# A change to a kernel

A Trainium2 kernel in raw Bass. Each change is traced through the code before it is run; then its result is given, and at the end why.

## The inputs

From the reference program:

~~~python
D_MODEL = 2048
BATCH = 1
SEQ = 256
DEPTH = 1
MEM_LEN = 256
MEM_HEADS = 4
MEM_HEAD_DIM = D_MODEL // MEM_HEADS
BLOCK_Q = 128
SB_HEADS = 8
SB_HEAD_DIM = D_MODEL // 16
SB_WIDTH = SB_HEADS * SB_HEAD_DIM
DIFF_HEADS = 8
DIFF_V_DIM = D_MODEL // 16
DIFF_QK_DIM = DIFF_V_DIM // 2
DIFF_Q_WIDTH = DIFF_HEADS * 2 * DIFF_QK_DIM
DIFF_WIDTH = DIFF_HEADS * DIFF_V_DIM
MIX_WIDTH = SB_WIDTH + DIFF_WIDTH
IN_SPLITS = (SB_WIDTH, SB_WIDTH, SB_WIDTH, DIFF_Q_WIDTH, DIFF_Q_WIDTH, DIFF_WIDTH)
IN_WIDTH = sum(IN_SPLITS)
ROPE_DIM = DIFF_QK_DIM // 4
ROPE_THETA = 500000.0
PEER_HEADS = 8
N_KEYS = 128
N_EXPERTS = N_KEYS * N_KEYS
PEER_TOPK = 16
PEER_QUERY_DIM = 256
PEER_HALF = PEER_QUERY_DIM // 2
PEER_TOKEN_BLOCK = 128
LN_EPS = 1e-5
RMS_EPS = 1e-6
DEEPNORM_ALPHA = (2 * DEPTH) ** 0.25
DEEPNORM_BETA = (8 * DEPTH) ** -0.25
kernel_name = "hybrid_stickbreak_diffattn_peer_deepnorm"
_drawn_inputs = setup_inputs
def setup_inputs(seed: int = 0) -> dict:
    key = jax.random.key(seed)
    ks = jax.random.split(key, 24)
    f32 = jnp.float32
    beta = DEEPNORM_BETA
    nrm = lambda k, shape: jax.random.normal(k, shape, dtype=f32)
    col_scale = jnp.concatenate([jnp.ones((2 * SB_WIDTH,), f32), beta * jnp.ones((SB_WIDTH,), f32),
                                 jnp.ones((2 * DIFF_Q_WIDTH,), f32), beta * jnp.ones((DIFF_WIDTH,), f32)])
    mkv_scale = jnp.concatenate([jnp.ones((D_MODEL,), f32), beta * jnp.ones((D_MODEL,), f32)])
    return {
        "x": nrm(ks[0], (BATCH, SEQ, D_MODEL)),
        "mem": nrm(ks[1], (BATCH, MEM_LEN, D_MODEL)),
        "w_in": nrm(ks[2], (DEPTH, D_MODEL, IN_WIDTH)) * (D_MODEL ** -0.5) * col_scale,
        "sb_norm_gain": 1.0 + 0.02 * nrm(ks[3], (DEPTH, SB_HEADS, SB_HEAD_DIM)),
        "df_lambda": 0.1 * nrm(ks[4], (DEPTH, 4, DIFF_QK_DIM)),
        "df_subln_gain": 1.0 + 0.02 * nrm(ks[5], (DEPTH, DIFF_V_DIM)),
        "w_o": nrm(ks[6], (DEPTH, MIX_WIDTH, D_MODEL)) * (MIX_WIDTH ** -0.5) * beta,
        "ln1_gain": 1.0 + 0.02 * nrm(ks[7], (DEPTH, D_MODEL)),
        "ln1_bias": 0.02 * nrm(ks[8], (DEPTH, D_MODEL)),
        "w_mq": nrm(ks[9], (DEPTH, D_MODEL, D_MODEL)) * (D_MODEL ** -0.5),
        "w_mkv": nrm(ks[10], (DEPTH, D_MODEL, 2 * D_MODEL)) * (D_MODEL ** -0.5) * mkv_scale,
        "w_mo": nrm(ks[11], (DEPTH, D_MODEL, D_MODEL)) * (D_MODEL ** -0.5) * beta,
        "ln2_gain": 1.0 + 0.02 * nrm(ks[12], (DEPTH, D_MODEL)),
        "ln2_bias": 0.02 * nrm(ks[13], (DEPTH, D_MODEL)),
        "w_pq": nrm(ks[14], (DEPTH, D_MODEL, PEER_HEADS * PEER_QUERY_DIM)) * (D_MODEL ** -0.5),
        "peer_sub_keys": nrm(ks[15], (DEPTH, 2, N_KEYS, PEER_HALF)) * (PEER_HALF ** -0.5),
        "peer_u": nrm(ks[16], (DEPTH, N_EXPERTS, D_MODEL)) * (D_MODEL ** -0.5),
        "peer_v": nrm(ks[17], (DEPTH, N_EXPERTS, D_MODEL)) * beta,
        "ln3_gain": 1.0 + 0.02 * nrm(ks[18], (DEPTH, D_MODEL)),
        "ln3_bias": 0.02 * nrm(ks[19], (DEPTH, D_MODEL)),
    }
def setup_inputs(seed=0):
    import zlib
    import numpy as np
    out = dict(_drawn_inputs(seed))
    spreads = {}
    factors = {'df_lambda': 3.234,
     'ln3_gain': 23.036,
     'ln3_bias': 23.541,
     'df_subln_gain': 2.676,
     'sb_norm_gain': 2.927}
    for name, (base, spread) in spreads.items():
        noise = np.random.default_rng([zlib.crc32(name.encode()), seed]).standard_normal(out[name].shape)
        drawn = base * np.exp(spread * noise) if base else spread * noise
        out[name] = __import__('jax').numpy.asarray(drawn.astype(out[name].dtype))
    for name, factor in factors.items():
        out[name] = (out[name] * factor).astype(out[name].dtype)
    return out
~~~

## The kernel

This version passes the check below. Parts that the changes do not touch are left out, as marked.

~~~python
import math
from collections import namedtuple
from contextlib import ExitStack
import concourse.bass as bass
from concourse import mybir
F32 = mybir.dt.float32
F32R = mybir.dt.float32r
U32 = mybir.dt.uint32
ALU = mybir.AluOpType
ACT = mybir.ActivationFunctionType
AX_X = mybir.AxisListType.X
P = 128
BANK = 512
# ... lines 14 to 18 left out
ALPHA = 2.0 ** 0.25
class Steps:
    def __init__(self, eng, sem):
        self.eng, self.sem, self.base, self.n = eng, sem, 0, 0
    def did(self, ins):
        ins.then_inc(self.sem, 1)
        self.n += 1
    def wait(self, but=0):
        self.eng.wait_ge(self.sem, self.base + self.n - but)
    def enter(self, i, per):
        self.start, self.per = self.base + self.n, per
        self.base, self.n = self.start + i * per, 0
    def leave(self, times):
        assert self.n == self.per, (self.n, self.per)
        self.base, self.n = self.start + times * self.per, 0
def layer_program(nc, x, mem, w_in, sb_gain, df_lambda, df_gain, w_o, ln1_g, ln1_b, w_mq, w_mkv,
                  w_mo, ln2_g, ln2_b, w_pq, sub_keys, peer_u, peer_v, ln3_g, ln3_b, rope, out):
    D = x.shape[2]
    NT = x.shape[1] // P
    T = NT * P
    KB = D // P
    SK = 2
    NS = KB // SK
    NP = D // BANK
# ... lines 43 to 51 left out
    SB_SCALE, DF_SCALE, M_SCALE = DH ** -0.5, QD ** -0.5, (D // MH) ** -0.5
# ... lines 53 to 57 left out
    x2_dram = nc.dram_tensor("x2_scratch", (P, NT * D), F32, kind="Internal").ap()
# ... lines 59 to 61 left out
    with ExitStack() as ctx:
        def sb(name, cols, dt=F32):
            return ctx.enter_context(nc.sbuf_tensor(name, [P, cols], dt))
        def sem(name):
            return ctx.enter_context(nc.semaphore(name))
        RC = NT * D
        RAW, SPLIT = 8, 4
        SC = SK * BANK
        base = -(-nc.sbuf_base // 32) * 32
        TEMPS = 5632
        MASKS = 3 * P + T
        arena = sb("arena", 7 * RC + (RAW + 2 * SPLIT) * SC + TEMPS + MASKS + SBW)
        def at(name, col, cols, dt=F32):
            return nc.alloc_sbuf_tensor_at(name, [P, cols], dt, offset=base + 4 * col)
        RING = (RAW + 2 * SPLIT) * SC
        HOME = {n: RING + s * RC for s, n in enumerate((2, 4, 6, 0, 1, 3, 5))}
        TA = RING + 7 * RC
        r0, r1, r2, r3, r4, r5, r6 = [at(f"region{n}", HOME[n], RC) for n in range(7)]
        p0, p1, p3, p4 = [at(f"parts{n}", HOME[n], RC, F32R) for n in (0, 1, 3, 4)]
        ring = at("weight_ring", 0, RING)
        ta = at("temps", TA, TEMPS)
# ... lines 83 to 87 left out
        before, neg_after, neg_ones = [masks[:, n * P:(n + 1) * P] for n in range(3)]
# ... lines 89 to 102 left out
        x1T = coT = x2T = parts(p1, p3)
# ... lines 104 to 106 left out
        z1 = rows(r0)
        x1 = rows(r2)
        df_qk = rows(r3)
        gain_b, bias_b = r4[:, 0:D], r4[:, D:2 * D]
        x_in, mkT, x2 = rows(r5), blocks(r5), rows(r5)
        mem_in, mv, key_scores = rows(r6), rows(r6), rows(r6)
        def slots(r, n, first=0):
# ... lines 114 to 120 left out
        SPREAD = SEARCHES - EARLY - DENSE
        NATIVE = 6 * DENSE
        PER = 18
        PICKED = 16
        GROUPED = P // PICKED
        ET = T - PICKED
# ... lines 127 to 136 left out
        xw = r0
        E = at("experts", 0, NKEY * ET)
# ... lines 139 to 152 left out
        def by_mixed(a):
            return a.rearrange("p (h k q s) -> p h k q s", h=2, q=4, s=32)
        def mixed_parts(q):
            return [(slice((2 * q + n) * T, (2 * q + n + 1) * T), 2 * (q % 2) + n) for n in range(2)]
# ... lines 157 to 161 left out
        small = sb("small", 128)
# ... lines 163 to 172 left out
        k_st = ta[:, 0:512]
        df_st = ta[:, 512:1536].rearrange("p (t q c) -> p t q c", t=NT, q=2)
        ZC = 3 * P
        e_z = [ta[:, 1536 + n * ZC:1536 + (n + 1) * ZC] for n in range(2)]
        sp_z = [ta[:, 2304 + n * ZC:2304 + (n + 1) * ZC] for n in range(2)]
        sb_n = ta[:, 1536:2048].rearrange("p (b c) -> p b c", b=4)
        dfT = [ta[:, 3072 + n * 512:3584 + n * 512] for n in range(2)]
        pT = [ta[:, 3072 + n * 512:3072 + n * 512 + ZC] for n in range(2)]
# ... lines 181 to 187 stand in the diff
        keys_in = ta[:, 0:2 * NKEY]
        Temps = namedtuple("Temps", "sc left cand cand_left hot hot_v val ixf ijf picked top idxf gsum ntop ix pos ij")
        def search_temps(r, c):
            def f(first, cols):
                return r[:, c + first:c + first + cols]
# ... lines 193 to 207 left out
        stats = small[:, 65:113].rearrange("p (t q c) -> p t q c", t=NT, c=6)
        mvar = small[:, 113:117].rearrange("p (t c) -> p t c", t=NT)
        veps, rstd = small[:, 117:119], small[:, 119:121]
        ps = ctx.enter_context(nc.psum_tensor("ps", [P, 8, BANK], F32))
        def bank(b, n=1):
            return ps[:, b:b + n, :].rearrange("p b c -> p (b c)")
        x_landed = [sem(f"x_landed{q}") for q in range(NP)]
        mem_landed, small_landed = sem("mem_landed"), sem("small_landed")
        w_landed = [sem(f"w_landed{s}") for s in range(RAW)]
        hi_ready, lo_ready, w_used = sem("hi_ready"), sem("lo_ready"), sem("w_used")
# ... lines 218 to 224 stand in the diff
        z_ready, dfT_ready, dfT_copied = sem("z_ready"), sem("dfT_ready"), sem("dfT_copied")
        e_ready, sp_ready = sem("e_ready"), sem("sp_ready")
        s_ready, stick_ready = sem("s_ready"), sem("stick_ready")
        smax_ready, p_ready, wexp_in, wexp_out = sem("smax_ready"), sem("p_ready"), sem("wexp_in"), sem("wexp_out")
# ... lines 229 to 233 left out
        var_ready, rstd_ready, x_ready = sem("var_ready"), sem("rstd_ready"), sem("x_ready")
# ... lines 235 to 256 left out
        PS = 2 * NS
# ... lines 258 to 260 left out
        MQ0 = WO0 + NP // 2
        MO0 = MQ0 + NP // 2
        PQ0 = MO0 + NP // 2
        BODIES = SBH // 2
        CREDIT = 2
# ... lines 266 to 269 left out
        def _(sp):
            def load_x(qs):
                for q in qs:
                    cols = slice(q * BANK, (q + 1) * BANK)
                    sp.dma_start(x_in[:, :, cols], x_rows[:, :, cols]).then_inc(x_landed[q], 16)
            def load_pair(w, i, pair, first=False):
                for j in range(PS):
                    if not (first and j < RAW):
                        sp.wait_ge(lo_ready, pair * PS + (j + 1 - RAW))
                    cols = w[0][:, bass.ds(i * 2 * BANK + (j // NS) * BANK, BANK)]
                    src = cols.rearrange("(s k p) n -> s p k n", s=NS, p=P)[j % NS]
                    dst = raw[j % RAW].rearrange("p (k n) -> p k n", k=SK)
                    sp.dma_start(dst, src).then_inc(w_landed[j % RAW], 16)
# ... lines 283 to 286 left out
            sp.dma_start(mem_in, mem_rows).then_inc(mem_landed, 16)
            with sp.Fori(1, IN_PAIRS) as i:
                load_pair(w_in, i, i)
            for w, first_pair in ((w_mkv, MKV0), (w_o, WO0), (w_mq, MQ0), (w_mo, MO0)):
                with sp.Fori(0, w.shape[2] // (2 * BANK)) as i:
                    load_pair(w, i, i + first_pair)
            def load_query_weights(pair, js):
                rows_of = w_pq[0].rearrange("(m q k s) n -> m q s k n", m=2, q=4, k=KB // 2)
                for j in js:
                    sp.wait_ge(lo_ready, (PQ0 + pair) * PS + (j + 1 - RAW))
                    m, k = j % NS // 4, SK * (j % 4)
                    cols = slice((2 * pair + j // NS) * BANK, (2 * pair + j // NS + 1) * BANK)
                    for q in range(4):
# ... lines 300 to 306 stand in the diff
                sp.dma_start(dst, by_mixed(x2[P - PICKED:P, 1, :])[:, c // 4, :, c % 4]).then_inc(spilled, 16)
            load_query_weights(0, range(12, PS))
            load_query_weights(1, range(PS))
            def load_u(i, h, slot):
                src = peer_u[0][bass.ds(i * P, P), h * (D // 2):(h + 1) * (D // 2)]
                src = src.rearrange("(c r) (q x) -> q r c x", c=4, q=4)
                for q in range(4):
                    dst = u_raw[slot][32 * q:32 * q + 32, :].rearrange("p (c x) -> p c x", c=4)
                    sp.dma_start(dst, src[q]).then_inc(u_landed[slot], 16)
            sp.wait_ge(spilled, 16 * 9)
            sp.wait_ge(turned, 32)
            for u in range(US):
                load_u(u // 2, u % 2, u)
            for u in range(US, 8):
                sp.wait_ge(u_turned, u - US + 1)
                load_u(u // 2, u % 2, u % US)
            with sp.Fori(0, (UNITS - 8) // 6 - 0) as n:
                for k in range(6):
                    u = 8 + k
                    sp.wait_ge(u_turned, n * 6 + (u - US + 1))
                    load_u(n * 3 + u // 2, u % 2, u % US)
            for u in range(8 + (UNITS - 8) // 6 * 6, UNITS):
                sp.wait_ge(u_turned, u - US + 1)
                load_u(u // 2, u % 2, u % US)
            def load_gates(i, b):
                sp.dma_start(g_ring[b][:, 0:ET], gates_by_expert[bass.ds(i * P, P), 0:ET]).then_inc(g_landed[b], 16)
            def load_v(i, b, first=False):
                for n in range(2):
                    if first and b == 0:
                        sp.wait_ge(u_turned, UNITS - n)
                    elif not first:
                        sp.wait_ge(v_lo_ready, i * 4 + (2 * n + 2 - 8))
                    sp.dma_start(v_raw[2 * b + n], peer_v[0][bass.ds(i * NKEY, NKEY), n * HALF:(n + 1) * HALF])\
                        .then_inc(v_landed[2 * b + n], 16)
            sp.wait_ge(g_added, NT * PH * TOPK * 16)
# ... lines 342 to 345 left out
            with sp.Fori(1, NKEY // 2) as i:
                for b in range(2):
                    sp.wait_ge(e_scaled, i * 2 + (b - 1))
                    load_gates(i * 2 + b, b)
                    load_v(i * 2 + b, b)
            for n in range(2 * NT):
                t, cols = n // 2, slice(n % 2 * D // 2, (n % 2 + 1) * D // 2)
                sp.wait_ge(y_ready, n + 1)
                sp.dma_start(out_rows[:, t, cols], y_out[:, t, cols]).then_inc(y_stored, 16)
            sp.wait_ge(y_stored, 16 * 2 * NT)
        @block.tensor
        def _(pe):
            def turn(src, group, nth):
                if nth >= 4:
                    pe.wait_ge(turned_taken, nth - 3)
                for k in (2 * group, 2 * group + 1):
                    for t in range(NT):
                        c = (k % 2) * T + t * P
                        m = nc.tensor.transpose(ps[:, 4 + nth % 4, c:c + P], src[:, t, k * P:(k + 1) * P], ident[:, :])
                m.then_inc(turned, 1)
            def slices(kind, js, pair, acts, par, spare):
                b0 = 2 * par
                for j in js:
                    if j % NS == 0:
                        pe.wait_ge(proj_taken, pair * 2 + j // NS + CREDIT - spare)
                    pe.wait_ge(lo_ready, pair * PS + j + 1)
                    hi, lo = w_hi[j % SPLIT], w_lo[j % SPLIT]
                    for k in range(SK):
                        kk = j % NS * SK + k
                        a_hi, a_lo = acts[0][kk], acts[1][kk]
                        first, last = kk == 0, kk == KB - 1
                        if kind == "rows":
                            for t in range(NT):
                                for n, (a, w) in enumerate(((a_hi, hi), (a_hi, lo), (a_lo, hi))):
                                    m = nc.tensor.matmul(ps[:, b0 + t, :], a[:, t * P:(t + 1) * P],
                                                         w[:, k * BANK:(k + 1) * BANK],
                                                         start=first and n == 0, stop=last and n == 2)
                        else:
                            for nb in range(4):
                                for n, (a, w) in enumerate(((a_hi, hi), (a_lo, hi), (a_hi, lo))):
                                    m = nc.tensor.matmul(ps[:, b0 + nb // 2, (nb % 2) * T:(nb % 2 + 1) * T],
                                                         w[:, k * BANK + nb * P:k * BANK + (nb + 1) * P], a,
                                                         start=first and nb % 2 == 0 and n == 0,
                                                         stop=last and nb % 2 == 1 and n == 2,
                                                         skip_group_check=True)
                    m.then_inc(w_used, 1)
            def panel(kind, s, pair, acts):
                slices(kind, range(s * NS, (s + 1) * NS), pair, acts, s, 1)
            def section(kind, first_pair, pairs, acts):
                with pe.Fori(first_pair, first_pair + pairs) as pair:
                    for s in range(2):
                        panel(kind, s, pair, acts)
            def rest_of_pair(pair, acts):
                slices("cols", range(4, NS), pair, acts, 0, 1)
                panel("cols", 1, pair, acts)
# ... lines 401 to 417 left out
            def attention_body(b, kind):
# ... lines 419 to 470 left out
                for hh in range(2):
                    pe.wait_ge(pT_copied, b * 2 + hh + 1 + CREDIT)
# ... lines 473 to 480 left out
                pe.wait_ge(o_normed, b * 2 + 1 + CREDIT)
# ... lines 482 to 484 left out
                slices(kind, range(12, 16), pair, memT, 0, 0)
                pe.wait_ge(o_normed, b * 2 + 2 + CREDIT)
# ... lines 487 to 489 left out
            with pe.Fori(0, BODIES // 2) as b:
                attention_body(b, "cols")
            with pe.Fori(BODIES // 2, BODIES) as b:
                attention_body(b, "rows")
# ... lines 494 to 511 stand in the diff
                for t in range(NT):
                    for kb in range(MB):
                        m = nc.tensor.matmul(ps[:, 4 + h, t * T:(t + 1) * T], cqT[:, h * MB + kb, t * P:(t + 1) * P],
                                             mkT[:, h * MB + kb, :], start=kb == 0, stop=kb == MB - 1)
# ... lines 516 to 533 left out
                m.then_inc(co_ready, 1)
            pe.wait_ge(co_copied, KB // 2)
            section("rows", MO0, NP // 2, coT)
            pe.wait_ge(keys_landed, 16)
            for n in range(2):
# ... lines 539 to 545 stand in the diff
                for t in range(NT):
                    for n in range(4):
                        m = nc.tensor.matmul(ps[:, 4 + 2 * s + t, n * P:(n + 1) * P], pq_st[s][:, n, t * P:(t + 1) * P],
# ... lines 549 to 555 stand in the diff
                key_products(pair, 1)
            def native_unit(i, h, slot, b):
                pe.wait_ge(u_turned, i * 2 + (h + 1))
                for k in range(KB // 2):
                    kk = h * (KB // 2) + k
                    m = nc.tensor.matmul(ps[:, b, 0:ET], u_t[slot][:, k * P:(k + 1) * P], xw[:, kk * T:kk * T + ET],
                                         start=kk == 0, stop=kk == KB - 1)
# ... lines 563 to 586 left out
            done = NATIVE // 2 + SPREAD * PER // 2
# ... lines 588 to 632 left out
        def _(act):
# ... lines 634 to 639 left out
            act.sem_inc(proj_taken, CREDIT)
            act.sem_inc(ks_copied, CREDIT)
            act.sem_inc(oT_copied, CREDIT)
            act.sem_inc(gelu_ready, HELD)
            act.sem_inc(pT_copied, CREDIT)
            def copy_turned(dst, nth, groups):
                for g in groups:
# ... lines 647 to 661 stand in the diff
                    if isinstance(pair, int) and nth > QUERY_LOADS:
                        act.wait_ge(w_landed[j % RAW], QUERY_LOADS * 16 + (nth - QUERY_LOADS) * 64)
                    else:
                        act.wait_ge(w_landed[j % RAW], nth * 16)
                    if not start:
                        act.wait_ge(w_used, pair * PS + (j + 1 - SPLIT))
                    nc.scalar.activation(w_hi[j % SPLIT], raw[j % RAW], ACT.Copy).then_inc(hi_ready, 1)
            def take(kind, dst, col, pair, s, b0):
                act.wait_ge(w_used, pair * PS + (s + 1) * NS)
                if kind == "rows":
                    nc.scalar.activation(dst[:, :, bass.ds(col, BANK)], ps[:, b0:b0 + 2, :],
# ... lines 673 to 681 stand in the diff
                with act.Fori(0, pairs) as i:
                    split_pair(i + first_pair,
                               lambda s: take(kind, dst, (i * 2 + s) * width, i + first_pair, s, 2 * s))
            for n in range(2):
                copy_turned(p0, 0, range(4 * n, 4 * n + 4))
                split_hi(0, range(2 * n, 2 * n + 2), start=True)
            act.wait_ge(roped, 1)
            nc.scalar.activation(lam_e, lam_s, ACT.Exp).then_inc(roped, 1)
            section("cols", r1, 0, 2, 2 * BANK)
# ... lines 691 to 694 left out
            def attention_body(b, kind):
                for hh in range(2):
                    act.wait_ge(dfT_ready, b * 2 + hh + 1)
                    nc.scalar.activation(dfT[hh], ps[:, 4 + hh, :], ACT.Copy).then_inc(dfT_copied, 1)
                pair = b + MKV0
                for hh in range(2):
                    act.wait_ge(z_ready, b * 2 + hh + 1)
                    for dst, src, func, scale in ((e_z[hh], ps[:, 2 + hh, 0:ZC], ACT.Copy, SB_SCALE),
                                                  (sp_z[hh], e_z[hh], ACT.Abs, 1.0), (sp_z[hh], sp_z[hh], ACT.Exp, -1.0)):
                        steps.did(nc.scalar.activation(dst, src, func, scale=scale))
                        steps.wait()
                    nc.scalar.activation(sp_z[hh], sp_z[hh], ACT.Ln, bias=1.0).then_inc(e_ready, 1)
                    split_hi(pair, (4 + 2 * hh, 5 + 2 * hh))
                act.wait_ge(smax_ready, b + 1)
                for hh in range(2):
                    for st in range(2):
# ... lines 711 to 713 left out
                        m = nc.scalar.activation(s_t1[hh][:, st, :], s_t1[hh][:, st, :], ACT.Exp,
                                                 bias=nmx[:, 4 + n:5 + n], scale=DF_SCALE,
# ... lines 716 to 720 left out
                dst, width = (r5, 2 * BANK) if kind == "cols" else (mv, BANK)
# ... lines 722 to 730 left out
                for hh in range(2):
                    act.wait_ge(pT_ready, b * 2 + hh + 1)
                    nc.scalar.activation(pT[hh], ps[:, 4 + hh, 0:ZC], ACT.Copy).then_inc(pT_copied, 1)
# ... lines 734 to 740 left out
                nc.scalar.activation(p1[:, bass.ds(b * 2 * T, 2 * T)], ps[:, 2, :], ACT.Copy).then_inc(oT_hi, 1)
                split_hi(pair, range(16, 19))
                take(kind, dst, i * 2 * width + width, pair, 1, 0)
                split_hi(pair, [19])
                act.wait_ge(oT_ready, b * 2 + 2)
                nc.scalar.activation(p1[:, bass.ds(b * 2 * T + SBH * T, 2 * T)], ps[:, 7, :],
                                     ACT.Copy).then_inc(oT_hi, 1)
            act.preload_act_table_set("natural_log_exp_and_others")
            for first, kind in ((0, "cols"), (BODIES // 2, "rows")):
                with act.Fori(first, first + BODIES // 2) as b:
                    steps.enter(b - first if first else b, 6)
                    attention_body(b, kind)
# ... lines 753 to 760 stand in the diff
                    n = 2 * h + t
                    m = nc.scalar.activation(c_p[:, h, t, :], ps[:, 4 + h, t * T:(t + 1) * T], ACT.Exp,
                                             bias=nmx[:, n:n + 1], scale=M_SCALE, accum_out=dsum[:, n:n + 1])
                m.then_inc(cp_ready, 1)
            for h in range(MH):
                act.wait_ge(cT_ready, h + 1)
                nc.scalar.activation(c_pT[:, h, :, :], ps[:, h, :].rearrange("p (m q) -> p m q", m=NT),
                                     ACT.Copy).then_inc(cT_copied, 1)
            for g in range(KB // 2):
                act.wait_ge(co_ready, g + 1)
                nc.scalar.activation(p1[:, g * 2 * T:(g + 1) * 2 * T], ps[:, 4 + g % 4, :], ACT.Copy)\
                    .then_inc(co_hi, 1)
            for pair in range(MO0, MO0 + NP // 2):
# ... lines 774 to 780 stand in the diff
            def gate_exps(n, tk):
                act.wait_ge(top_ready, n + 1)
                nc.scalar.activation(tk.ntop, tk.top[:, 0:1], ACT.Copy, scale=-1.0).then_inc(ntop_ready, 1)
                act.wait_ge(ntop_ready, n + 1)
                nc.scalar.activation(tk.top, tk.top, ACT.Exp, bias=tk.ntop, accum_out=tk.gsum).then_inc(gexp_ready, 1)
            def gate_shares(n, tk):
                act.wait_ge(gexp_ready, n + 1)
                act.wait_ge(gsum_ready, n + 1)
                nc.scalar.activation(gate_all[:, bass.ds(n * TOPK, TOPK)], tk.top, ACT.Copy, scale=tk.gsum).then_inc(gate_ready, 1)
            for i in range(NP // 2):
                def take_scores(s):
                    act.wait_ge(ks_ready, i * 2 + s + 1)
                    nc.scalar.activation(key_scores[:, :, bass.ds((i * 2 + s) * BANK, BANK)],
                                         ps[:, 4 + 2 * s:6 + 2 * s, :], ACT.Copy).then_inc(ks_copied, 1)
                def take_queries(s):
                    act.wait_ge(w_used, (PQ0 + i) * PS + (s + 1) * NS)
                    if s == 0:
                        act.wait_ge(ks_copied, i * 2 + CREDIT)
# ... lines 799 to 805 stand in the diff
                    copy_scores(0, tk_first, 1)
                    split_hi(PQ0, range(12, 19))
                    take_queries(1)
                    split_hi(PQ0, [19])
# ... lines 810 to 812 left out
                    split_hi(PQ0, range(20, 23))
# ... lines 814 to 825 left out
            def take_hidden(i, b):
                act.wait_ge(u_used, i * 2 + 2)
                nc.scalar.activation(E[:, bass.ds(i * ET, ET)], ps[:, b, 0:ET], ACT.Gelu).then_inc(gelu_ready, 1)
            def unit_hi(u, slot):
                act.wait_ge(u_turned, u + 1)
                nc.scalar.activation(u_hi[slot][:, :], u_t[slot][:, :], ACT.Copy).then_inc(u_hi_ready, 1)
# ... lines 832 to 857 left out
            done = NATIVE + SPREAD * PER
# ... lines 859 to 904 left out
        def _(pool):
# ... lines 906 to 910 left out
            steps.wait()
# ... lines 912 to 923 left out
            steps.wait()
# ... lines 925 to 930 left out
            for n in range(P * T // ZW):
                pool.wait_ge(w_used, 5 * n + 4)
                pool.dma_start(by_part[n], zeros).then_inc(zeroed, 16)
            def power(src, dst, nth):
                pool.wait_ge(ms_ready, nth)
                nc.gpsimd.tensor_tensor(dst, src, nhalf, ALU.pow).then_inc(rms_ready, 1)
# ... lines 937 to 941 left out
            def stage(b):
                nc.gpsimd.tensor_copy(k_st, r1[:, bass.ds(b * 2 * T + SBH * T, 2 * T)]).then_inc(k_staged, 1)
                src = df_qk.rearrange("p t (q c) -> p t q c", q=2)[:, :, :, bass.ds(b * 2 * P, 2 * P)]
# ... lines 945 to 951 left out
            pool.wait_ge(proj_taken, 2 * MKV0 + CREDIT)
            pool.wait_ge(roped, 3)
            stage(0)
            with pool.Fori(0, BODIES - 1) as b:
                attention_body(b)
            powers(BODIES - 1)
            pool.wait_ge(w_used, WO0 * PS)
# ... lines 959 to 965 stand in the diff
                else:
                    for c in range(8):
                        src = b[0].rearrange("(c k s) -> c k s", c=8, s=32)[c]
# ... lines 969 to 980 stand in the diff
                                   sub_keys[0].rearrange("s n d -> n s d")).then_inc(keys_landed, 16)
            def carry_wait():
                pool.sem_inc(waited, 1)
            pool.wait_ge(ks_ready, NP)
            pool.memset(fold, 0.0).then_inc(fold_set, 1)
            pool.wait_ge(fold_set, 1)
            for j in range(4):
                d = slice(32 * j, 32 * j + 32)
                nc.gpsimd.tensor_tensor(fold[d, P - 16:P], ident[d, 32 * j:32 * j + 16], ident[d, 32 * j + 16:32 * j + 32],
                                        ALU.add).then_inc(fold_set, 1)
            pool.wait_ge(fold_set, 5)
            for n in range(NT * PH):
# ... lines 993 to 997 left out
                for j in range(n * TOPK, (n + 1) * TOPK):
                    pool.indirect_dma_start(gates_by_one, bass.IndirectOffsetOnAxis(ap=idx_all[:, j:j + 1], axis=0),
                                            gate_all[:, j:j + 1], None, compute_op=ALU.add).then_inc(g_added, 16)
# ... lines 1001 to 1013 left out
            for c in range(LINES):
# ... lines 1015 to 1018 left out
                pool.indirect_dma_start(lines[c % 3], None, (peer_u if c < PICKED else peer_v)[0],
                                        bass.IndirectOffsetOnAxis(ap=line_of[:, k:k + 1], axis=0)).then_inc(line_landed[c % 3], 16)
# ... lines 1021 to 1023 left out
            for n in range(16):
                t, q = divmod(n, 8)
                pool.wait_ge(e_lo_ready, NKEY - 31 + n)
                src = by_mixed(x2_dram[:, t * D:(t + 1) * D])[:, q // 4, :, q % 4]
                dst = x2_back[:, t, q * T:(q + 1) * T].rearrange("p (k s) -> p k s", s=32)
                pool.dma_start(dst, src).then_inc(x2_landed, 16)
# ... lines 1030 to 1033 left out
        def _(dve):
# ... lines 1035 to 1038 left out
            def turned_lo(dst, nth, groups):
                for g in groups:
                    hi, lo = [r[:, g * 2 * T:(g + 1) * 2 * T] for r in dst]
                    dve.wait_ge(turned_hi, nth + g + 1)
                    nc.vector.tensor_tensor(lo, ps[:, 4 + (nth + g) % 4, :], hi.bitcast(F32),
                                            ALU.subtract).then_inc(turned_taken, 1)
            def split_lo(pair, js):
                for j in js:
                    dve.wait_ge(hi_ready, pair * PS + j + 1)
                    nc.vector.tensor_tensor(w_lo[j % SPLIT], raw[j % RAW], w_hi[j % SPLIT].bitcast(F32),
                                            ALU.subtract).then_inc(lo_ready, 1)
# ... lines 1050 to 1095 left out
            def attention_body(b):
# ... lines 1097 to 1112 left out
                steps.wait()
# ... lines 1114 to 1116 left out
                steps.wait()
                nc.vector.tensor_scalar(nmx, mx, -DF_SCALE, None, ALU.mult).then_inc(smax_ready, 1)
                for hh in range(2):
                    dve.wait_ge(stick_ready, b * 2 + hh + 1)
                    nc.vector.tensor_tensor(e_z[hh], e_z[hh], ps[:, 2 + hh, 0:ZC], ALU.add).then_inc(wexp_in, 1)
# ... lines 1122 to 1128 left out
                for hh in range(2):
                    p2 = (s_t0[:, 2 * hh + 1, :], s_t1[hh][:, 1, :])
                    p1 = (s_t0[:, 2 * hh, :], s_t1[hh][:, 0, :])
# ... lines 1132 to 1134 left out
                    steps.wait()
# ... lines 1136 to 1147 left out
            def mixed_rests(b, kind, src_bank):
                dve.wait_ge(oT_hi, b * 2 + kind + 1)
                nc.vector.tensor_tensor(mixed_lo[:, kind, :, bass.ds(b * T, T)],
                                        ps[:, src_bank, :].rearrange("p (h t) -> p h t", h=2),
                                        p1[:, bass.ds(b * 2 * T + kind * SBH * T, 2 * T)].bitcast(F32)
                                        .rearrange("p (h t) -> p h t", h=2), ALU.subtract).then_inc(oT_copied, 1)
            with dve.Fori(0, BODIES) as b:
                steps.enter(b, 17)
# ... lines 1156 to 1210 stand in the diff
                                              AX_X, ALU.max))
                nc.vector.tensor_scalar(nmx[:, 2 * h:2 * h + 2], mx[:, 2 * h:2 * h + 2], -M_SCALE, None,
                                        ALU.mult).then_inc(cmax_ready, 1)
            for h in range(MH):
                dve.wait_ge(cp_ready, h + 1)
                chain(nc.vector.reciprocal(rsum[:, 2 * h:2 * h + 2], dsum[:, 2 * h:2 * h + 2]))
                for t in range(NT):
                    m = nc.vector.tensor_scalar(c_p[:, h, t, :], c_p[:, h, t, :], rsum[:, 2 * h + t:2 * h + t + 1], None,
                                                ALU.mult)
                m.then_inc(cn_ready, 1)
            for g in range(KB // 2):
                hi, lo = [r[:, g * 2 * T:(g + 1) * 2 * T] for r in (p1, p3)]
# ... lines 1223 to 1229 stand in the diff
                    dve.wait_ge(u_used, u - (US - 1))
                nc.vector.transpose(u_t[slot][:, :].rearrange("p (k c r) -> p c k r", k=KB // 2, c=4),
                                    u_raw[slot][:, :].rearrange("p (c k s) -> p c k s", c=4, k=KB // 2)).then_inc(u_turned, 1)
            def unit_lo(u, slot):
                dve.wait_ge(u_hi_ready, u - (NATIVE - 1))
                nc.vector.tensor_tensor(u_lo[slot][:, :], u_t[slot][:, :], u_hi[slot][:, :].bitcast(F32),
                                        ALU.subtract).then_inc(u_lo_ready, 1)
            def search(n, tk, gap):
# ... lines 1238 to 1283 left out
                steps.did(nc.vector.tensor_reduce(tk.picked, grid(tk.hot_v), AX_X, ALU.add))
                gap(13)
                steps.did(nc.vector.scalar_tensor_tensor(out=tk.idxf, in0=tk.picked[:, 0:16], scalar=float(NKEY),
                                                         in1=tk.picked[:, 16:32], op0=ALU.mult, op1=ALU.add))
                dve.wait_ge(gexp_ready, n + 1)
                nc.vector.reciprocal(tk.gsum, tk.gsum).then_inc(gsum_ready, 1)
                gap(14)
# ... lines 1291 to 1297 stand in the diff
                    if k % 2 == 1:
                        split_lo(PQ0, [13 + 8 * n + k // 2])
                dve.wait_ge(sc_ready, n + 1)
                search(n, tk_first, rest_between)
                split_lo(PQ0, [20 + 8 * n])
            split_lo(PQ0, range(13 + 8 * EARLY, 2 * PS))
# ... lines 1304 to 1306 left out
            for m in range(DENSE):
                def turn_between(k):
                    steps.wait()
# ... lines 1310 to 1322 left out
            def spread_search(m, tk):
# ... lines 1324 to 1326 left out
                search(m + (EARLY + DENSE), tk, lambda k: turn_and_lo(PER - 15 + k, m, steps.wait))
# ... lines 1328 to 1334 left out
            done = NATIVE + SPREAD * PER
# ... lines 1336 to 1344 left out
            def scale(i, b):
                dve.wait_ge(g_landed[b], i // 2 * 16 + 16 if isinstance(i, int) else i * 8 + (16 - 8 * b))
                now = E[:, bass.ds(i * ET, ET)]
# ... lines 1348 to 1454 left out
~~~

## The check

Each version is built for the chip and then run in the instruction-level simulator with its race detector on. The run must end, and the outputs must be finite and agree with the reference within bounds. A version can fail by a data race, a semaphore race, a deadlock, NaN or inf, wrong values, a read of memory that it has not written, or a refusal by the build. The simulator fills memory that was never written with NaN and refuses most reads of bytes that still belong to an earlier tile.

## Change 1, to the kernel above

~~~diff
--- before.py
+++ after.py
@@ -181,7 +181,6 @@
         s_t0 = ta[:, 4096:4608].rearrange("p (b c) -> p b c", b=4)
         df_n = ta[:, 4096:4608].rearrange("p (b c) -> p b c", b=4)
         s_t1 = [ta[:, 4608 + n * 512:5120 + n * 512].rearrange("p (s c) -> p s c", s=2) for n in range(2)]
-        whole = [ta[:, 2048 + n * 512:2560 + n * 512] for n in range(4)]
         c_p = ta[:, 0:MH * NT * T].rearrange("p (h t m) -> p h t m", h=MH, t=NT)
         c_pT = ta[:, 2048:4096].rearrange("p (h m q) -> p h m q", h=MH, m=NT)
         pq_st = [r2[:, s * 1024:1024 + s * 1024].rearrange("p (b t) -> p b t", b=4) for s in range(2)]
@@ -218,7 +217,7 @@
         pool_step, dve_step, act_step = sem("pool_step"), sem("dve_step"), sem("act_step")
         consts_ready = sem("consts_ready")
         turned, turned_hi, turned_taken = sem("turned"), sem("turned_hi"), sem("turned_taken")
-        turned_lo_ready = sem("turned_lo_ready")
+        xw_copied = sem("xw_copied")
         proj_taken = sem("proj_taken")
         roped = sem("roped")
         k_staged, df_staged = sem("k_staged"), sem("df_staged")
@@ -300,7 +299,7 @@
                         dst = raw[j % RAW][32 * q:32 * q + 32, :].rearrange("p (k n) -> p k n", k=SK)
                         sp.dma_start(dst, rows_of[m][q][:, k:k + SK, cols]).then_inc(w_landed[j % RAW], 16)
             load_query_weights(0, range(12))
-            sp.wait_ge(x_ready, 2 * NP)
+            sp.wait_ge(x_ready, 16)
             sp.dma_start(x2_dram, r5[:, :]).then_inc(spilled, 16)
             for c in range(8):
                 dst = picked_dram.rearrange("t (c k s) -> t c k s", c=8, s=32)[:, c]
@@ -494,18 +493,22 @@
             pe.wait_ge(oT_copied, 2 * BODIES + CREDIT)
             pe.wait_ge(proj_taken, 2 * WO0 + CREDIT)
             section("rows", WO0, NP // 2, mixedT)
-            def turn_norm(src, nth, first_chunk, pair, acts, chunks):
+            def turn_norm(src, nth, done, pair, acts):
+                def turn_group(g):
+                    pe.wait_ge(x_ready, done + g + 1)
+                    if done and g >= 4:
+                        pe.wait_ge(xw_copied, g - 3)
+                    turn(src, g, nth + g)
+                turn_group(0)
                 for g in range(8):
-                    if g % chunks == 0:
-                        pe.wait_ge(x_ready, first_chunk + g // 2 + chunks // 2)
-                    turn(src, g, nth + g)
-                    if g in (3, 7):
-                        pe.wait_ge(turned_lo_ready, nth - 16 + g // 2 + 1)
-                        slices("cols", range(g // 2 - 1, g // 2 + 1), pair, acts, 0, 1)
-                pe.wait_ge(turned_taken, nth + 8)
-                pe.wait_ge(turned_lo_ready, nth - 8)
-            turn_norm(x1, 16, 0, MQ0, x1T, 2)
-            rest_of_pair(MQ0, x1T)
+                    if g == 0:
+                        turn_group(1)
+                    pe.wait_ge(turned_taken, nth + g + 1)
+                    slices("cols", [g], pair, acts, 0, 1)
+                    if g + 2 < 8:
+                        turn_group(g + 2)
+            turn_norm(x1, 16, 0, MQ0, x1T)
+            panel("cols", 1, MQ0, x1T)
             section("cols", MQ0 + 1, NP // 2 - 1, x1T)
             pe.wait_ge(proj_taken, 2 * MO0 + CREDIT)
             for h in range(MH):
@@ -539,7 +542,7 @@
                 m = nc.tensor.transpose(ps[:, 7, n * P:(n + 1) * P], keys_in[:, n * NKEY:(n + 1) * NKEY], ident[:, :])
             m.then_inc(keysT_ready, 1)
             pe.wait_ge(keysT_copied, 1)
-            turn_norm(x2, 24, 4, PQ0, x2T, 4)
+            turn_norm(x2, 24, 8, PQ0, x2T)
             def key_products(pair, s):
                 pe.wait_ge(proj_taken, pair * 2 + s + 1 + CREDIT)
                 pe.wait_ge(ks_copied, pair * 2 + s - 2 * PQ0 + CREDIT - 1)
@@ -549,7 +552,8 @@
                                              keysT[:, (n % 2) * NKEY:(n % 2 + 1) * NKEY], start=True, stop=True)
                 m.then_inc(ks_ready, 1)
             for pair in range(PQ0, PQ0 + NP // 2):
-                slices("cols", range(4 if pair == PQ0 else 0, NS), pair, x2T, 0, 1)
+                if pair > PQ0:
+                    slices("cols", range(NS), pair, x2T, 0, 1)
                 slices("cols", range(8, 10), pair, x2T, 1, 1)
                 key_products(pair, 0)
                 slices("cols", range(10, 16), pair, x2T, 1, 1)
@@ -647,15 +651,16 @@
                     act.wait_ge(turned, nth + g + 1)
                     nc.scalar.activation(dst[:, g * 2 * T:(g + 1) * 2 * T], ps[:, 4 + (nth + g) % 4, :],
                                          ACT.Copy).then_inc(turned_hi, 1)
-            def copy_turned_whole(dst, nth, whole_of):
+            def copy_turned_norm(nth, pair, whole=None):
                 for g in range(8):
                     act.wait_ge(turned, nth + g + 1)
-                    nc.scalar.activation(dst[:, g * 2 * T:(g + 1) * 2 * T], ps[:, 4 + g % 4, :], ACT.Copy)\
+                    nc.scalar.activation(p1[:, g * 2 * T:(g + 1) * 2 * T], ps[:, 4 + g % 4, :], ACT.Copy)\
                         .then_inc(turned_hi, 1)
-                    if whole_of is whole and g >= 4:
-                        act.wait_ge(turned_lo_ready, g - 3)
-                    nc.scalar.activation(whole_of[g % len(whole_of)], ps[:, 4 + g % 4, :], ACT.Copy)\
-                        .then_inc(turned_taken, 1)
+                    if whole is not None:
+                        nc.scalar.activation(whole[:, g * 2 * T:(g + 1) * 2 * T], ps[:, 4 + g % 4, :], ACT.Copy)\
+                            .then_inc(xw_copied, 1)
+                    if 2 <= g < 6:
+                        split_hi(pair, [g + 2])
             def split_hi(pair, js, start=False):
                 for j in js:
                     nth = pair * (PS // RAW) + j // RAW + 1
@@ -673,9 +678,9 @@
                                          ACT.Copy).then_inc(proj_taken, 1)
                 else:
                     nc.scalar.activation(dst[:, bass.ds(col, 2 * BANK)], bank(b0, 2), ACT.Copy).then_inc(proj_taken, 1)
-            def split_pair(pair, take_panel=lambda s: None):
+            def split_pair(pair, take_panel=lambda s: None, first=4):
                 for s in range(2):
-                    split_hi(pair, range(4 + 8 * s, 11 + 8 * s))
+                    split_hi(pair, range(first if s == 0 else 12, 11 + 8 * s))
                     take_panel(s)
                     split_hi(pair, [11 + 8 * s])
             def section(kind, dst, first_pair, pairs, width=BANK):
@@ -753,8 +758,10 @@
                 steps.leave(BODIES // 2)
             with act.Fori(WO0, WO0 + NP // 2) as pair:
                 split_pair(pair)
-            copy_turned_whole(p1, 16, whole)
-            section("cols", r0, MQ0, NP // 2, 2 * BANK)
+            copy_turned_norm(16, MQ0)
+            for i in range(NP // 2):
+                split_pair(i + MQ0, lambda s: take("cols", r0, (i * 2 + s) * 2 * BANK, i + MQ0, s, 2 * s),
+                           first=4 if i else 8)
             for h in range(MH):
                 act.wait_ge(cmax_ready, h + 1)
                 for t in range(NT):
@@ -774,7 +781,7 @@
                 split_pair(pair)
             act.wait_ge(keysT_ready, 1)
             nc.scalar.activation(keysT[:, :], ps[:, 7, 0:2 * NKEY], ACT.Copy).then_inc(keysT_copied, 1)
-            copy_turned_whole(p1, 24, [xw[:, g * 2 * T:(g + 1) * 2 * T] for g in range(8)])
+            copy_turned_norm(24, PQ0, xw)
             def copy_scores(n, tk, panels=NP):
                 act.wait_ge(ks_copied, panels + CREDIT)
                 nc.scalar.activation(tk.sc, r6[:, bass.ds(n * 2 * NKEY, 2 * NKEY)], ACT.Copy).then_inc(sc_ready, 1)
@@ -799,7 +806,7 @@
                     nc.scalar.activation(pq_st[s].rearrange("p b t -> p (b t)"), bank(2 * s, 2),
                                          ACT.Copy).then_inc(proj_taken, 1)
                 if i == 0:
-                    split_hi(PQ0, range(4, 11))
+                    split_hi(PQ0, range(8, 11))
                     take_queries(0)
                     split_hi(PQ0, [11])
                     take_scores(0)
@@ -959,7 +966,7 @@
             pool.dma_start(z1, x_rows).then_inc(z_landed, 16)
             for n, (g, b) in enumerate(((ln1_g, ln1_b), (ln2_g, ln2_b))):
                 if n:
-                    pool.wait_ge(x_ready, 4 * n)
+                    pool.wait_ge(x_ready, 8 * n)
                 pool.dma_start(gain_b, g[0].partition_broadcast(P)).then_inc(gb_landed, 16)
                 if n == 0:
                     pool.dma_start(bias_b, b[0].partition_broadcast(P)).then_inc(gb_landed, 16)
@@ -969,12 +976,6 @@
                         pool.dma_start(by_mixed(bias_b)[:, c // 4, :, c % 4], src.partition_broadcast(P)).then_inc(gb_landed, 16)
                 pool.wait_ge(var_ready, n + 1)
                 nc.gpsimd.tensor_tensor(rstd, veps, nhalf[:, 0:NT], ALU.pow).then_inc(rstd_ready, 1)
-                for g in range(8):
-                    hi, lo = [r[:, g * 2 * T:(g + 1) * 2 * T] for r in (p1, p3)]
-                    pool.wait_ge(turned_hi, (n + 2) * 8 + g + 1)
-                    pool.wait_ge(turned_taken, (n + 2) * 8 + g + 1)
-                    src = xw[:, g * 2 * T:(g + 1) * 2 * T] if n else whole[g % 4]
-                    nc.gpsimd.tensor_tensor(lo, src, hi.bitcast(F32), ALU.subtract).then_inc(turned_lo_ready, 1)
                 if n == 0:
                     pool.wait_ge(cT_ready, MH)
                     pool.dma_start(keys_in.rearrange("p (s d) -> p s d", s=2),
@@ -1156,55 +1157,69 @@
                 attention_body(b)
             steps.leave(BODIES)
             def residual(z, x_old, first_pair):
-                with dve.Fori(0, NP // 2) as i:
-                    steps.enter(i, 2)
-                    for s in range(2):
-                        q = i * 2 + s
-                        cols = bass.ds(q * BANK, BANK)
-                        split_lo(i + first_pair, range(4 + 8 * s, 11 + 8 * s))
-                        dve.wait_ge(w_used, (i + first_pair) * PS + (s + 1) * NS)
-                        nc.vector.scalar_tensor_tensor(out=z[:, :, cols], in0=x_old[:, :, cols], scalar=ALPHA,
-                                                       in1=ps[:, 2 * s:2 * s + 2, :], op0=ALU.mult,
-                                                       op1=ALU.add).then_inc(proj_taken, 1)
-                        split_lo(i + first_pair, [11 + 8 * s])
-                        dve.wait_ge(proj_taken, i * 2 + (2 * first_pair + s + 1 + CREDIT))
-                        for t in range(NT):
-                            m = nc.vector.bn_stats(small[:, bass.ds(q * 6 + (65 + t * NP * 6), 6)], z[:, t, cols])
-                        steps.did(m)
-                steps.leave(NP // 2)
-            def norm(z, dst, nth):
-                steps.wait()
+                for q in range(NP):
+                    pair, s = first_pair + q // 2, q % 2
+                    cols = slice(q * BANK, (q + 1) * BANK)
+                    split_lo(pair, range(4 + 8 * s, 11 + 8 * s))
+                    dve.wait_ge(w_used, pair * PS + (s + 1) * NS)
+                    for t in range(NT):
+                        m = nc.vector.scalar_tensor_tensor(out=z[:, t, cols], in0=x_old[:, t, cols], scalar=ALPHA,
+                                                           in1=ps[:, 2 * s + t, :], op0=ALU.mult, op1=ALU.add)
+                        if t == NT - 1:
+                            m.then_inc(proj_taken, 1)
+                        else:
+                            steps.did(m)
+                    if q < NP - 1:
+                        split_lo(pair, [11 + 8 * s])
+                    steps.wait()
+                    for t in range(NT):
+                        if t == NT - 1:
+                            dve.wait_ge(proj_taken, q + (2 * first_pair + 1 + CREDIT))
+                        steps.did(nc.vector.bn_stats(stats[:, t, q, :], z[:, t, cols]))
+            def norm(z, dst, nth, turned_before, pair):
                 for t in range(NT):
+                    steps.wait(but=NT - 1 - t if t < NT - 1 else 1)
                     steps.did(nc.vector.bn_aggr(mvar[:, t, :], stats[:, t].rearrange("p q c -> p (q c)")))
                 steps.wait()
                 nc.vector.tensor_scalar(veps, mvar[:, :, 1], LN_EPS, None, ALU.add).then_inc(var_ready, 1)
                 dve.wait_ge(gb_landed, (32, 32 + 16 + 128)[nth])
-                for q in range(NP):
-                    cols = slice(q * BANK, (q + 1) * BANK)
+                def pieces(a, g):
+                    if not nth:
+                        return [a[:, g * T:(g + 1) * T]]
+                    by_block = a.rearrange("p (h q k s) -> p h k q s", h=2, q=4, s=32)
+                    return [by_block[:, g // 4, 2 * (g % 4) + n] for n in range(2)]
+                def out_pieces(a, g):
+                    if not nth:
+                        return [a[:, g * T:(g + 1) * T]]
+                    return [a[:, (2 * g + n) * P:(2 * g + n + 1) * P].rearrange("p (q s) -> p q s", q=4) for n in range(2)]
+                def normalize(g):
                     for t in range(NT):
-                        for c, mixed in mixed_parts(q) if nth else [(cols, None)]:
-                            out, z_in, gain = dst[:, t, cols], z[:, t, c], gain_b[:, c]
-                            if nth:
-                                out = by_mixed(dst[:, t])[:, q // 2, :, mixed]
-                                z_in, gain = [a.rearrange("p (k s) -> p k s", k=KB // 2) for a in (z_in, gain)]
-                            m = nc.vector.scalar_tensor_tensor(out=out, in0=z_in, scalar=mvar[:, t, 0:1], in1=gain,
+                        for o, i, gain in zip(out_pieces(dst[:, t], g), pieces(z[:, t], g), pieces(gain_b, g)):
+                            m = nc.vector.scalar_tensor_tensor(out=o, in0=i, scalar=mvar[:, t, 0:1], in1=gain,
                                                                op0=ALU.subtract, op1=ALU.mult)
                         steps.did(m)
-                    if q == 0:
+                    if g == 0:
                         dve.wait_ge(rstd_ready, nth + 1)
                     for t in range(NT):
                         steps.wait(but=NT - 1 - t)
-                        now, bias = dst[:, t, cols], bias_b[:, cols]
-                        if nth:
-                            now, bias = [by_mixed(a)[:, q // 2, :, 2 * (q % 2):2 * (q % 2) + 2] for a in (dst[:, t], bias_b)]
+                        now, bias = [a[:, g * T:(g + 1) * T] for a in (dst[:, t], bias_b)]
                         m = nc.vector.scalar_tensor_tensor(out=now, in0=now, scalar=rstd[:, t:t + 1], in1=bias,
                                                            op0=ALU.mult, op1=ALU.add)
                     m.then_inc(x_ready, 1)
+                normalize(0)
+                for g in range(8):
+                    if g < 7:
+                        normalize(g + 1)
+                    turned_lo((p1, p3), turned_before, [g])
+                    if g == 0:
+                        split_lo(pair - 1, [PS + 3])
+                    if 3 <= g < 7:
+                        split_lo(pair, [g + 1])
             dve.wait_ge(z_landed, 16)
             residual(z1, z1, WO0)
-            norm(z1, x1, 0)
-            with dve.Fori(MQ0, MQ0 + NP // 2) as pair:
-                split_lo(pair, range(4, 20))
+            norm(z1, x1, 0, 16, MQ0)
+            split_lo(MQ0, range(8, 20))
+            split_lo(MQ0 + 1, range(4, 20))
             for h in range(MH):
                 dve.wait_ge(cs_ready, h + 1)
                 chain(nc.vector.tensor_reduce(mx[:, 2 * h:2 * h + 2], ps[:, 4 + h, :].rearrange("p (t m) -> p t m", t=NT),
@@ -1223,7 +1238,7 @@
                 dve.wait_ge(co_hi, g + 1)
                 nc.vector.tensor_tensor(lo, ps[:, 4 + g % 4, :], hi.bitcast(F32), ALU.subtract).then_inc(co_copied, 1)
             residual(x1, x1, MO0)
-            norm(x1, x2, 1)
+            norm(x1, x2, 1, 24, PQ0)
             def turn_unit(u, slot, nth, held=True):
                 dve.wait_ge(u_landed[slot], nth * 64)
                 if held:
@@ -1291,7 +1306,7 @@
                 nc.vector.tensor_scalar(idx_all[:, bass.ds(n * TOPK, TOPK)], tk.idxf, float(T), token[:, bass.ds(n, 1)],
                                         ALU.mult, ALU.add).then_inc(idx_ready, 1)
             GROUPS = 13
-            split_lo(PQ0, range(4, 13))
+            split_lo(PQ0, range(8, 13))
             for n in range(EARLY):
                 def rest_between(k):
                     steps.wait()
~~~

### Trace

1. The hunks, in order:
 - `whole` (views of `ta`) is dropped.
 - `turned_lo_ready` is replaced by `xw_copied`.
 - The spill on sync waits `x_ready` 16.
 - `turn_norm` is rewritten: PE alternates turn groups (banks 4-7) with single slices (banks 0-1).
 - PQ0 skips its panel 0.
 - `copy_turned_norm` copies to `p1` and optionally `xw`, and takes in `split_hi` 4..7.
 - `split_pair` gains `first`, and the MQ section on ACT is unrolled.
 - PQ0's `split_hi` starts at 8.
 - The gain load waits `8 * n`, and Pool's low-part loop is removed.
 - DVE `residual` and `norm` are rewritten, and the `split_lo` ranges move.

2. `x_ready`. `normalize(g)` ends in `m.then_inc(x_ready, 1)` for eight g, so there are 8 per norm and 16 in all. PE waits `done + g + 1` with done 0 or 8: 1..8, then 9..16. Pool waits 8 before overwriting `gain_b`, which is after norm 1's last read. Sync waits 16. The counts agree.

3. `turned_taken`. It previously came from ACT's whole copy and now comes from `turned_lo((p1, p3), turned_before, [g])` on DVE, still one per group. For nth=16, `turned_lo` waits `turned_hi` 17+g and reads bank 4+(16+g)%4, the bank that `turn(src, g, 16+g)` writes. `turn` waits `nth - 3`: group 4 (nth 20) waits 17, which means group 0 was taken. Bank reuse is guarded.

4. Does DVE produce every low slice once and in order? For WO0, residual panel q=0 gives j 4..10, then 11; q=3 gives 12..18 and skips 19. `norm` then issues `split_lo(pair - 1, [PS + 3])`, that is 19, at g=0, and 4,5,6,7 at g=3..6. After it come `range(8, 20)` for MQ0 and `range(4, 20)` for MQ0+1. The MO residual starts at 4 again, and after norm 2 comes `range(8, 13)`. No slice is missing or repeated.

5. ACT high slices. WO's last `split_pair` ends with 19. `copy_turned_norm` gives g+2 for g=2..5, which is 4..7. `first=8` gives 8,9,10, then take, 11, 12..18, take, 19. With i=1, `first` is 4. PQ0 gives 4..7 there, then `range(8, 11)`. Order is kept; `range(12, ...)` equals the old 4+8.

6. Can PE, ACT and DVE block one another?
 - PE: T0 T1, S0, T2, S1, T3, S2, T4, S3, T5, S4, T6, S5, T7, S6, S7, with Sg after taken g.
 - ACT: C0 C1 C2 H4 C3 H5 C4 H6 C5 H7 C6 C7.
 - DVE: N0 N1 t0 L3 N2 t1 N3 t2 N4 t3 L4 N5 t4 L5 N6 t5 L6 N7 t6 L7 t7.
 - H4 needs `w_used` MQ0*16+1, so S0, which needs t0 and L0. L0..L2 were made in the residual.
 - Middle: S4 needs t4 and L4. L4 precedes t4, and H4 precedes C3. C4 needs T4, which follows S2 and N4. All are earlier.
 - Last: S7 needs t7 and L7. H7 needs S3, which needs t3 and L3. T7 follows S5 and needs N7, which DVE reaches after L6, whose H6 needs only S2.
 No cycle is formed.

7. Does sync's wait block loads that PE needs? It loads query slices 0..11 first, and j=11 waits `lo_ready` PQ0*16+4, which is L3. N7 needs no slice above 7 through the S, H and L chain. It closes.

8. Partial readiness of operands. Slice j uses kk=2j and 2j+1, i.e. `p1`/`p3` columns of group j, written by C_j and t_j. S_j waits `turned_taken` nth+j+1, and t_j waits `turned_hi`. Bytes precede reads. Old readers of `p1`/`p3` (mixed or `coT`) ended by the residual's last `w_used` wait.

9. Residual. Step t=0 is a `did`, and t=1 increments `proj_taken`. `bn_stats` t=0 follows `steps.wait()`. t=1 waits q+2*first_pair+1+2, exactly this panel plus the credit. Columns 65+24t+6q equal `stats[:, t, q, :]`. In `norm`, t=0 waits all but one step (only `bn_stats` t=1 is outstanding), and t=1 waits all but `bn_aggr` 0. Both statistics are finished before being read, as the Trainium skill's VectorE page demands by warning that a same-engine read after write needs a semaphore.

10. Norm 2's permutation. Old output column h*1024+k*128+q*32+s came from z column h*1024+q*256+k*32+s. New: block 2g+n has h=g//4, k=2(g%4)+n. `by_block` has axes p h k q s over a source (h q k s), so indexing h and k leaves [P,4,32] at the right columns. The gain goes the same way. `bias_b` was loaded mixed, so a flat slice fits. For g=7, n=1, block 15 gives h=1, k=7. Values hold. Each group writes exactly the 256 columns that `turn` reads.

11. Removed Pool loop. It held the keys load after the turns; the load still waits `cT_ready` MH, which follows the reads of `c_p` it overlays. Pool's second round waits `x_ready` 8 and `var_ready` 2. The removed `whole` and `turned_lo_ready` have no printed user left.

12. `xw` copies. ACT writes `xw` (r0) in norm 2, after PE's score products have read r0. PE's T4..T7 wait `xw_copied` 1..4, so banks are not rewritten early. For X4..X7, the key products wait `proj_taken` from `take_queries`, later on ACT, whose queue the skill calls strict FIFO. The region is covered.

13. Is there a bank conflict in norm 2? After C_g increments `turned_hi`, ACT reads bank 4+g%4 again for `xw` while DVE's `turned_lo` may read that same bank. Nothing orders the two reads. The Trainium skill's PSUM page says ScalarE and VectorE reads of one bank and quadrant at one time do collide on silicon. The bytes are only read by both, so as a memory race neither access changes what the other sees. The printed check speaks of a race detector in a simulator; whether it reports read against read is not shown. This stays open as the one suspicion.

14. Weighing: counts, slice order, blocking and permutation all close. The open point is the read pair in step 13, a conflict only if reads count. The riskiest new access is DVE's PSUM read in `turned_lo`, whose data is closed by `dve.wait_ge(turned_hi, nth + g + 1)`. The forecast is a pass, with a bank conflict as the alternative.

Verdict before the run: it passes the check (chance of passing: 70 in 100).

### Result

The version failed with a data race.

~~~text
PsumBankConflict: PSUM bank conflict (core 0): DVE READ(ps) and the earlier Activation READ(ps) both use PSUM bank 4, partitions 0-31, and nothing orders them: the earlier instruction is Activation instruction #464 and engine DVE is only synchronized with Activation instructions through #463.
Prior Instruction I-8154 : ACT Activation out=[dt.float32@region0_49_set:[[4096, 128], [1, 512]]] in=[dt.float32@ps_set+2048:[[4096, 128], [1, 512]], 0, 1, 0] func=ActivationFunctionType.Copy  update:S[xw_copied]++1
Current Instruction I-10840 : DVE TensorTensor wait:S[turned_hi]>=25 out=[dt.float32r@parts3_58_set:[[4096, 128], [1, 512]]] in=[dt.float32@ps_set+2048:[[4096, 128], [1, 512]], dt.float32@parts1_57_set:[[4096, 128], [1, 512]]] op=AluOpType.subtract  update:S[turned_taken]++1
~~~

## Trying a fix

Step 13 found this. Activation's `xw` copy, #464, reads PSUM bank 4 while DVE's `turned_lo`, released by `turned_hi` 25, is ordered only after #463, the `p1` copy. DVE must also wait for `xw_copied` `g + 1` in the second norm.

~~~diff
--- before.py
+++ after.py
@@ -1211,4 +1211,6 @@
                     if g < 7:
                         normalize(g + 1)
+                    if nth:
+                        dve.wait_ge(xw_copied, g + 1)
                     turned_lo((p1, p3), turned_before, [g])
                     if g == 0:
~~~

Each `turned_lo` of the second norm now starts after both Activation reads of its bank. `xw_copied` rises once per group, to 8, and the first norm skips the wait. The `xw` copy follows its `p1` copy with no wait between them, and each new `split_hi` comes after it, so no cycle forms. The remaining risk is a later fault, such as a region reuse in left-out lines, that this stop hid. Chance of passing: 85 in 100.

The patched version passed the check.

The passing run confirms the order of the two reads. The patch cures the fault, though the patched version was not run on a chip. It gives up the overlap of each group's `xw` copy with DVE's subtract. PE's wait for `xw_copied` at groups 4 to 7 is now implied by `turned_taken` and stays harmless. The first norm, where `whole` is `None`, needs no such wait.

## Why change 1 failed

The rule stands in the Trainium skill's PSUM page: two engines on one bank and quadrant at once collide, ScalarE read with VectorE read included, with mostly wrong reader data. On a chip the two reads would collide wherever they overlap in time. Before the change ACT alone read these banks in both norms, and Pool subtracted from the SBUF copies in `whole` or `xw`.

The trace in hindsight. Step 13 found the exact pair and even cited that such reads collide on silicon, then left it open: "whether it reports read against read is not shown". To forecast a pass with that point open was an assumption in the kernel's favour. Its sentence that "neither access changes what the other sees" does not hold for a PSUM bank on a chip, since colliding readers mostly get wrong data. The printed lines already settled that nothing orders the pair, and the cited rule counts reads against reads, so the forecast should have leaned to a failure.

Step 14 then named DVE's PSUM read in `turned_lo` as the riskiest new access, which is the access that failed, but closed only its data with `turned_hi`. The hazard was the bank, not the bytes.

Step 3's "Bank reuse is guarded" holds for PE's writes but leaves out ACT's second read. Step 12 covers that read only against PE. In the patched version `turned_taken` also implies that the `xw` copy is done, so it guards both.

To carry over. When a change lets two engines read the same PSUM bank in the same 32-partition quadrant, check that a semaphore orders every read of one against the other's, including a second read issued after the increment that the other engine waits for; two reads collide too.
